# A change to a kernel

A Trainium2 kernel in raw Bass. Each change is traced through the code before it is run; then its result is given, and at the end why.

## The inputs

From the reference program:

~~~python
D_MODEL = 2048
BATCH = 1
SEQ = 256
DEPTH = 2
CHUNK = 64
N_MIXERS = 2
N_A = (DEPTH + N_MIXERS - 1) // N_MIXERS
N_B = DEPTH // N_MIXERS
NORM_EPS = 1e-6
SGU_BLOCK = 128
SGU_WIDTH = 2 * D_MODEL
SGU_GROUPS = 16
SGU_GROUP_DIM = SGU_WIDTH // SGU_GROUPS
MLA_HEADS = 16
Q_LORA_RANK = 448
KV_LORA_RANK = 512
QK_NOPE_DIM = 128
QK_ROPE_DIM = 64
V_HEAD_DIM = 128
MLA_WIDTH = MLA_HEADS * V_HEAD_DIM
ROPE_THETA = 10000.0
Q_BLOCK = 128
DEPTH_2 = 1
HG_HEADS = 8
HG_KDIM = 128
HG_VDIM = 128
HG_QF = HG_HEADS * HG_KDIM
HG_WIDTH = HG_HEADS * HG_VDIM
HG_CHUNK = 64
AT_HEADS = 16
AT_KV_HEADS = 2
AT_HEAD_DIM = 64
AT_GROUP = AT_HEADS // AT_KV_HEADS
AT_WIDTH = AT_HEADS * AT_HEAD_DIM
AT_KV_WIDTH = AT_KV_HEADS * AT_HEAD_DIM
WINDOW = 128
BLOCK = 128
D_FF = 4 * D_MODEL
EPS = 1e-6
SPLIT_SIZES = (HG_QF, HG_QF, HG_WIDTH, HG_WIDTH, AT_WIDTH, AT_KV_WIDTH, AT_KV_WIDTH, D_MODEL, D_MODEL)
D_IN = sum(SPLIT_SIZES)
_drawn_inputs = setup_inputs
def setup_inputs(seed=0):
    out = dict(first_inputs(seed))
    for name, value in second_inputs(seed + 1).items():
        if name != "x":
            out[name + "_2"] = value
    return out
def setup_inputs(seed=0):
    import zlib
    import numpy as np
    out = dict(_drawn_inputs(seed))
    spreads = {}
    factors = {'ada_b': 2.765,
     'sgu_norm_g': 5.411,
     'sgu_b_s': 4.506,
     'mla_q_norm_g': 7.779,
     'mla_kv_norm_g': 3.465,
     'q_norm_2': 3.831,
     'k_norm_2': 5.216,
     'sinks_2': 27.317}
    for name, (base, spread) in spreads.items():
        noise = np.random.default_rng([zlib.crc32(name.encode()), seed]).standard_normal(out[name].shape)
        drawn = base * np.exp(spread * noise) if base else spread * noise
        out[name] = __import__('jax').numpy.asarray(drawn.astype(out[name].dtype))
    for name, factor in factors.items():
        out[name] = (out[name] * factor).astype(out[name].dtype)
    return out
~~~

## The kernel

This version passes the check below. Parts that the changes do not touch are left out, as marked.

~~~python
from collections import namedtuple
from contextlib import ExitStack, contextmanager
import concourse.bass as bass
import numpy as np
from concourse import mybir
ALU = mybir.AluOpType
ACT = mybir.ActivationFunctionType
F32 = mybir.dt.float32
F32R = mybir.dt.float32r
BF16 = mybir.dt.bfloat16
U32 = mybir.dt.uint32
AX = mybir.AxisListType.X
P = 128
T = 2
S = 256
D = 2048
KT = D // P
W2 = 4096
NB = 512
EPS = 1e-6
# ... lines 21 to 24 left out
LAND = 96
# ... lines 26 to 28 left out
C_ID, C_TRI, C_ROPE, C_MASK, C_DIST, C_SLOPE, C_SIN, C_EVEN, C_END = 0, 128, 256, 512, 896, 1280, 1296, 1552, 1554
A_C, A_PRE, A_POST, A_MIX, A_FFN, A_KVG, A_ROWS = 0, 16, 48, 80, 96, 112, 116
B_ADA, B_BS, B_QG, B_ROWS = 0, 96, 112, 116
def constants():
# ... lines 33 to 53 left out
    def __init__(self, base=0):
        self.base, self.each, self.turn = base, 0, None
# ... lines 56 to 61 left out
        self.raw, self.chunk, self.acc, self.stg, self.tg, self.ada, self.nrm, self.dv, self.ac, self.po, self.head, self.swa, self.hg, self.sq, self.kept, self.bsq, self.sums, self.read, self.parts = self.by.values()
# ... lines 63 to 72 left out
        c.turn, c.base = None, start[k] + n_turns * c.each
# ... lines 74 to 130 left out
def ffn_plan():
# ... lines 132 to 135 left out
    for kind, c, b in FFN_UNITS:
# ... lines 137 to 141 left out
        for s in slabs:
# ... lines 143 to 145 left out
            landed[s] = LAND * times[k]
# ... lines 147 to 164 left out
def build(nc, d, out):
    ctx = ExitStack()
    with ctx:
        def sb(name, shape, dt=F32):
            return ctx.enter_context(nc.sbuf_tensor(name, shape, dt))
        def sem(name):
            return ctx.enter_context(nc.semaphore(name))
        cst = sb("cst", [P, C_END])
# ... lines 173 to 183 stand in the diff
        rows = sb("rows", [P, 272])
        ss, var, sd, rstd = (sb(k, [P, T]) for k in ("ss", "var", "sd", "rstd"))
        bss = sb("bss", [P, T, 4])
        xss = sb("xss", [P, T, 4])
        early = sb("early", [P, 1])
        cnt = sb("cnt", [P, T, 8, 6])
        agg, nmr = sb("agg", [P, 2 * T]), sb("nmr", [P, T])
        tick = sb("tick", [P, 1])
        a_hi = ctx.enter_context(nc.sbuf_tensor("a_hi", [P, KT, S], F32R, align_bytes=2 * CW))
        a_lo = ctx.enter_context(nc.sbuf_tensor("a_lo", [P, KT, S], F32R, align_bytes=2 * CW))
        hi = ctx.enter_context(nc.sbuf_tensor("hi", [P, CHUNKS, CW], F32R, align_bytes=2 * CW))
        lo = ctx.enter_context(nc.sbuf_tensor("lo", [P, CHUNKS, CW], F32R, align_bytes=2 * CW))
        x = sb("x", [P, T, D])
        v = sb("v", [P, T, W2])
        with nc.sbuf_tensor("y", [P, T, D], F32) as y:
# ... lines 199 to 201 left out
        raw = sb("raw", [P, RAWS, 2 * CW])
        stage = sb("stage", [P, T, NB])
        tf = sb("tf", [P, 2, NB])
        acc, acc_s, acc_b = sb("acc", [P, NB]), sb("acc_s", [P, NB]), sb("acc_b", [P, NB])
        with nc.sbuf_tensor("ws", [P, 16, P], F32) as ws, nc.sbuf_tensor("wt", [P, 16, P], F32) as wt, \
                nc.sbuf_tensor("gain", [P, W2], F32) as gain:
            xt = gain[:, :].rearrange("p (k s) -> p k s", k=KT)
        with ExitStack() as over:
# ... lines 210 to 224 left out
            nrm = ov("nrm", [P, 3, T, 18])
            w_nm, w_sum, w_es, w_rec = (ov(k, [P, T]) for k in ("w_nm", "w_sum", "w_es", "w_rec"))
            h_n = ov("h_n", [P, 3, T])
        b_hi = ctx.enter_context(nc.sbuf_tensor("b_hi", [P, KT, S], F32R, align_bytes=2 * CW))
        b_lo = ctx.enter_context(nc.sbuf_tensor("b_lo", [P, KT, S], F32R, align_bytes=2 * CW))
# ... lines 230 to 232 left out
        grow = v[:, 0, 0:D]
# ... lines 234 to 238 left out
        junk = stage[:, :, :].rearrange("p t n -> p (t n)").bitcast(BF16)
# ... lines 240 to 245 left out
        sums = cst[:, C_ROPE:C_SLOPE].rearrange("p (k s) -> p k s", k=4)
        first_kept, shared = acc_b[:, :], tf[:, 1, :]
        shared_12, shared_22 = acc[:, :], acc_s[:, :]
        ident = cst[:, C_ID:C_ID + P]
        tri = cst[:, C_TRI:C_TRI + P]
        ps = ctx.enter_context(nc.psum_tensor("ps", [P, 8, NB], F32))
# ... lines 252 to 259 stand in the diff
        t_turned, t_kept, t_hi, t_lo = (sem(k) for k in ("t_turned", "t_kept", "t_hi", "t_lo"))
        n_ss, n_var, n_sd, n_rstd, n_out = (sem(k) for k in ("n_ss", "n_var", "n_sd", "n_rstd", "n_out"))
        v_ready, ln_done, sp_turned, sp_kept, sp_mixed, vm_act, vm_vec = (sem(k) for k in ("v_ready", "ln_done", "sp_turned", "sp_kept", "sp_mixed", "vm_act", "vm_vec"))
        gain_cols, gate_turned, x_updated = sem("gain_cols"), sem("gate_turned"), sem("x_updated")
        dv_step, po_step = sem("dv_step"), sem("po_step")
        c_ready, kr_kept = sem("c_ready"), sem("kr_kept")
        m_qn_kept, m_kn_kept, m_v_kept, m_roped, m_scored, m_maxed, m_exped, m_turned, m_ptk, m_pv, m_rcp, m_out = (
            sem(k) for k in ("m_qn_kept", "m_kn_kept", "m_v_kept", "m_roped", "m_scored", "m_maxed", "m_exped", "m_turned", "m_ptk", "m_pv", "m_rcp", "m_out"))
        y_ready = sem("y_ready")
        q_cur, w_scored, w_maxed, w_exped, w_turned, w_ptk, w_pv, w_rcp, w_out = (
            sem(k) for k in ("q_cur", "w_scored", "w_maxed", "w_exped", "w_turned", "w_ptk", "w_pv", "w_rcp", "w_out"))
        h_in, h_fg, h_log, h_turned, h_cumk, h_diff, h_exp, h_prod, h_amm, h_am, h_ktk, h_upd, h_st, h_om, h_sq, h_v1, h_sd1, h_done = (
            sem(f"h_{k}") for k in ("in", "fg", "log", "turned", "cumk", "diff", "exp", "prod", "amm", "am", "ktk", "upd", "st", "om", "sq", "v1", "sd1", "done"))
        q_ss, q_sd, q_normed, q_turned, q_kept = (sem(k) for k in ("q_ss", "q_sd", "q_normed", "q_turned", "q_kept"))
        stored, ws_landed, ln_scaled = sem("stored"), sem("ws_landed"), sem("ln_scaled")
        vu_done = sem("vu_done")
        block_sq, gate_kept, y_gated = sem("block_sq"), sem("gate_kept"), sem("y_gated")
        gate_written, gate_landed = sem("gate_written"), sem("gate_landed")
        half_done, x_done = sem("half_done"), sem("x_done")
        xt_kept, rounded, scales, centred = sem("xt_kept"), sem("rounded"), sem("scales"), sem("centred")
        lb_diff, lb_exp, h_gn, h_kf = (sem(k) for k in ("lb_diff", "lb_exp", "h_gn", "h_kf"))
        wt_zero, h_a_zero = sem("wt_zero"), sem("h_a_zero")
        lb_ready = sem("lb_ready")
        w_mixed, x_mixed, x_mixed_hi, x_mixed_lo, p1_kept, up_relu = (
            sem(k) for k in ("w_mixed", "x_mixed", "x_mixed_hi", "x_mixed_lo", "p1_kept", "up_relu"))
        block = ctx.enter_context(nc.Block())
        def kslab(w, r, col, width=NB, kts=4):
            return w.rearrange("(k p) n -> p k n", p=P)[:, kts * r:kts * (r + 1), bass.ds(col, width)]
        def slab_read(sp, r):
            by_lo, count = LAST_READS[r]
            sp.wait_ge(lo_ready if by_lo else ada_read, count)
        def load(sp, n, *parts):
            k = n.raw.base % RAWS
            if n.raw.base >= RAWS:
                slab_read(sp, n.raw.base - RAWS)
            for place, source, adds in parts:
                sp.dma_start(place(raw[:, k, :]), source).then_inc(landed[k], adds)
            n.raw.base += 1
        def whole(kts=4, width=NB):
            return lambda s: s[:, 0:kts * width].rearrange("p (k n) -> p k n", k=kts)
        def sp_block(sp, n, w, col, k0=0, slabs=4, ada=None, half=0):
            for g in range(slabs):
                load(sp, n, (whole(), kslab(w, k0 + g, col), LAND))
                if ada is not None and g % 2:
                    load(sp, n, (whole(), kslab(ada[0], 2 * half + g // 2, ada[1]), LAND))
        def sp_pairs(sp, n, w, col, n_turns, k0=0, slabs=4, ada=None):
            for i in range(n_turns):
                for b in range(2):
                    a = None if ada is None else (ada[0], i * NB + ada[1])
                    sp_block(sp, n, w, i * (2 * NB) + (col + b * NB), k0, slabs, a, b)
# ... lines 310 to 320 stand in the diff
                (ra[A_FFN:A_FFN + 16], d["norm_ffn_2"].rearrange("a (r q) -> (a r) q", q=P)),
                (ra[A_KVG:A_KVG + 4], d["mla_kv_norm_g"].rearrange("a (r q) -> (a r) q", q=P)),
                (rb[B_ADA:B_ADA + 96], d["ada_b"].rearrange("a (r q) -> (a r) q", q=P)),
                (rb[B_BS:B_BS + 16], d["sgu_b_s"].rearrange("a g t -> (a g) t")),
                (rb[B_QG:B_QG + 4, 0:112], d["mla_q_norm_g"].rearrange("a (r q) -> (a r) q", q=112)),
            ]
# ... lines 327 to 341 stand in the diff
                    for b in range(4):
                        for g in range(4):
                            load(sp, n, (whole(), kslab(m, g, col + b * NB), LAND))
                            if g:
                                s = 3 * b + g - 1
                                sums = kslab(ada0, s, 9 * NB) if s < 4 else kslab(ada1, s % 4, (s // 4 - 1) * NB)
                                load(sp, n, (whole(), sums, LAND))
                elif j < 4:
                    sp_pairs(sp, n, m, col, 2, k0=k0, ada=(ada1, (2 * j - 2) * NB) if j else (ada0, 10 * NB))
            for b in range(4):
                for g in range(4):
                    load(sp, n, (whole(), kslab(wo, 4 + g, b * NB), LAND))
                    if g in ((1, 2) if b == 3 else (1, 3)):
                        load(sp, n, (whole(), kslab(ada1, 2 * (b % 2) + (1 if g > 1 else 0), (6 + b // 2) * NB), LAND))
            w = d["mla_w_in"][0]
            for g in range(8):
                if g < 4:
                    load(sp, n, (whole(), kslab(w, g, 448), LAND))
                else:
                    load(sp, n, (lambda s: whole()(s)[:, :, 0:448], kslab(w, g - 4, 0, 448), LAND))
            wk = w.rearrange("(k p) n -> p k n", p=P)
            load(sp, n, *((lambda s, q=q: whole(16, P)(s)[:, :, q * 32:(q + 1) * 32], wk[:, :, 960 + q // 2 * 32:992 + q // 2 * 32],
                           LAND - 48 if q == 3 else 16) for q in range(4)))
# ... lines 365 to 382 left out
            for r in range(len(chunks) // 2):
                parts = [p for e in range(2) for p in head_parts(*chunks[2 * r + e], e)]
                adds = [LAND - 16 * (len(parts) - 1)] + [16] * (len(parts) - 1)
                load(sp, n, *((place, source, add) for (place, source), add in zip(parts, adds)))
                if r % 2:
                    load(sp, n, (whole(), kslab(ada1, r // 2 % 4, (8 + r // 8) * NB), LAND))
            sp_pairs(sp, n, d["mla_w_out"][0], 0, 2)
            w = d["w_in_2"][0]
            for g in range(2):
                load(sp, n, (whole(8, 256), kslab(w, g, 5120, 256, 8), LAND))
            for b in range(2):
                sp_block(sp, n, w, 4096 + b * NB)
# ... lines 395 to 406 left out
            for slot, free, kind, c, b, s in FFN_LOADS:
# ... lines 408 to 416 left out
                sp.dma_start(to(raw[:, slot, :]), source).then_inc(landed[slot], LAND)
            o = out.rearrange("b (t p) n -> p (b t) n", p=P)
            for b in range(3):
                sp.wait_ge(stage_free, 2 + STAGED - 8 + 2 * (b + 1))
                sp.dma_start(o[:, :, b * NB:(b + 1) * NB], x[:, :, b * NB:(b + 1) * NB]).then_inc(stored, 16)
            for t, at in ((0, slice(D - NB, D)), (1, slice(D - NB, D - NB // 2))):
                sp.wait_ge(x_done, t + 1)
                sp.dma_start(o[:, t, at], x[:, t, at]).then_inc(stored, 16)
            sp.wait_ge(stored, 6 * 16)
# ... lines 426 to 457 left out
        def act_result(act, n, dst, func=ACT.Copy, aset=None, width=NB, normed=False):
            act.wait_ge(chunk_used, n.chunk.at(CHUNKS))
            if normed:
                act.wait_ge(n_rstd, n.nrm.base)
            for t in range(T):
# ... lines 463 to 466 left out
                nc.scalar.activation(to, ps[:, 2 * s + t, 0:width], func, scale=rstd[:, t:t + 1] if normed else 1.0).then_inc(acc_free, 1)
# ... lines 468 to 470 left out
        def mla_out(act, h):
            act.wait_ge(m_pv, 1 + h + 1)
            act.wait_ge(m_rcp, h + 1)
            for t in range(T):
                nc.scalar.activation(v[:, t, D + h * P:D + (h + 1) * P], ps[:, 5, t * P:(t + 1) * P], ACT.Copy,
                                     scale=m_rec[:, t:t + 1]).then_inc(m_out, 1)
# ... lines 477 to 493 left out
        def act_block_squares(act, n, src, b, waits=True):
            if waits:
                act.wait_ge(stage_free, 2 + n.stg.base)
            for t in range(T):
                act.wait_ge(block_sq, n.bsq.at(1))
                nc.scalar.activation(block_junk[:, t * NB:(t + 1) * NB], src[:, t, b * NB:(b + 1) * NB], ACT.Square,
                                     accum_out=bss[:, t, b:b + 1]).then_inc(block_sq, 1)
                n.bsq.base += 1
        def act_pairs_squared(act, n, dst, src, raws=8):
            with turns(act, n, 2, raw=raws, chunk=16, acc=4, stg=0 if dst else 4, bsq=4) as i:
                for b in range(2):
# ... lines 505 to 507 left out
                    for t in range(T):
# ... lines 509 to 513 left out
                        nc.scalar.activation(block_junk[:, t * NB:(t + 1) * NB], src[:, t, cols], ACT.Square,
                                             accum_out=bss[:, t, bass.ds(i * 2 + b, 1)]).then_inc(block_sq, 1)
                        n.bsq.base += 1
        def act_block_squared(act, n, b):
            cols = slice(b * NB, (b + 1) * NB)
            act_result(act, n, lambda t: y[:, t, cols])
            for t in range(T):
                act.wait_ge(acc_free, n.acc.at(3 + t))
                act.wait_ge(block_sq, n.bsq.at(1))
                nc.scalar.activation(gated_junk[:, t * NB:(t + 1) * NB], y[:, t, cols], ACT.Square,
                                     accum_out=bss[:, t, b:b + 1]).then_inc(block_sq, 1)
                n.bsq.base += 1
        def act_squares(act, n, src, ready=None):
            for t in range(T):
                if ready is not None:
                    act.wait_ge(x_updated, ready + t + 1)
                one = src(t)
                if n.sq.base or t:
                    act.wait_ge(n_ss, n.sq.base + t)
                nc.scalar.activation(junk[:, 0:one.shape[-1]], one, ACT.Square, accum_out=ss[:, t:t + 1]).then_inc(n_ss, 1)
            n.sq.base += 2
        def act_root(act, n):
            act.wait_ge(n_var, n.nrm.base + 1)
            if n.nrm.base:
                act.wait_ge(n_rstd, n.nrm.base)
            nc.scalar.activation(sd[:, :], var[:, :], ACT.Sqrt).then_inc(n_sd, 1)
            n.nrm.base += 1
# ... lines 541 to 558 left out
        def act_tile_root(act, n, t):
            act.wait_ge(n_var, n.nrm.base + 1)
            act.wait_ge(n_rstd, n.nrm.base)
            nc.scalar.activation(sd[:, t:t + 1], var[:, t:t + 1], ACT.Sqrt).then_inc(n_sd, 1)
            n.nrm.base += 1
        def act_tile_square(act, n, t, s):
            act.wait_ge(block_sq, n.bsq.at(1))
            act.wait_ge(n_ss, n.sq.base)
            nc.scalar.activation(tile_junk[:, 0:NB], ps[:, 2 * s + t, :], ACT.Square, accum_out=bss[:, t, 3:4]).then_inc(block_sq, 1)
            n.bsq.base += 1
        def act_x_square(act, n, t, b, updated):
            act.wait_ge(x_updated, updated)
            act.wait_ge(n_ss, n.sq.base - b % 2)
            nc.scalar.activation(tile_junk[:, b % 2 * NB:(b % 2 + 1) * NB], x[:, t, b * NB:(b + 1) * NB], ACT.Square, accum_out=xss[:, t, b:b + 1]).then_inc(n_ss, 1)
            n.sq.base += 1
        def act_pair(act, n, i, t, p, layer, rounds_only=False):
            act.wait_ge(t_turned, n.tg.base + 1)
            to = slice(t * P, (t + 1) * P)
            for e in range(0 if rounds_only else 2):
                k, bank = 2 * p + e, ps[:, 4 + i % 4, e * P:(e + 1) * P]
                if layer is None:
                    ins = nc.scalar.activation(a_hi[:, k, to], bank, ACT.Copy, scale=va[:, A_MIX + k:A_MIX + k + 1])
                else:
                    if i >= 4 and e == 0:
                        act.wait_ge(t_lo, n.tg.base - 3)
                    ins = nc.scalar.activation(turned_x[:, i % 4, e, :], bank, ACT.Identity,
                                               bias=mod[:, layer, k:k + 1], scale=hscale[:, k:k + 1])
# ... lines 586 to 593 left out
        def act_mixed_pair(act, n, up=None, between=None, late=None):
            place = FFN_PLACES[n.chunk.base]
            first = n.chunk.base
            def relu(t, second):
                one = v[:, t, up + second * NB:up + (second + 1) * NB]
                nc.scalar.activation(one, one, ACT.Relu, scale=rstd[:, t:t + 1]).then_inc(up_relu, 1)
            for s in range(PAIR):
# ... lines 601 to 608 left out
                if up is not None and s in (13, 14):
                    act.wait_ge(acc_free, n.acc.at(s - 8))
                    act.wait_ge(n_rstd, n.nrm.base)
# ... lines 612 to 619 left out
                    act.wait_ge(acc_free, done + t)
                    relu(t, 1)
            return None if up is None else second_block
        def act_sums(act, k, x_set):
            act.wait_ge(x_mixed, k)
            nc.scalar.activation(sum_hi[:, x_set, :, :], sums, ACT.Copy).then_inc(x_mixed_hi, 1)
# ... lines 626 to 638 stand in the diff
            for g in range(8):
                act.wait_ge(t_turned, g + 1)
                nc.scalar.activation(xt[:, 2 * g:2 * g + 2, :], ps[:, 3 + g % 2, :].rearrange("p (k s) -> p k s", k=2), ACT.Copy).then_inc(xt_kept, 1)
            def modulated(p):
                act.wait_ge(scales, p + 1)
                if p:
                    act.wait_ge(t_lo, 2 * p)
                for g in range(2 * p, 2 * p + 2):
                    for k in range(2 * g, 2 * g + 2):
                        ins = nc.scalar.activation(tf[:, g % 2, k % 2 * S:(k % 2 + 1) * S], xt[:, k, :], ACT.Identity,
                                                   bias=mod[:, 0, k:k + 1], scale=hscale[:, k:k + 1])
                    ins.then_inc(t_kept, 1)
                act_split(act, n, 2, a_hi[:, 4 * p:4 * p + 4, :], modulated=True, fresh=True)
            def scaled(k):
# ... lines 653 to 655 left out
                for t in range(T):
                    piece = v[:, t, g * NB:(g + 1) * NB]
                    nc.scalar.activation(piece, piece, ACT.Identity, bias=nmr[:, t:t + 1], scale=rstd[:, t:t + 1]).then_inc(ln_scaled, 1)
# ... lines 659 to 667 left out
            for p in range(PHASES):
                for j in range(PHASE_W):
# ... lines 670 to 672 left out
                    if p < 3 and j == 9:
                        modulated(p + 1)
                        if p == 2:
                            act.dma_start(gain[:, :], d["sgu_norm_g"][0].partition_broadcast(P)).then_inc(gain_landed, 16)
                    if p == 1 and j < 4:
                        place, name = [(rows[:, 0:128], "hg_norm_2"), (rows[:, 128:192], "q_norm_2"), (rows[:, 192:256], "k_norm_2"),
                                       (rows[:, 256:272], "sinks_2")][j]
                        act.dma_start(place, d[name][0].partition_broadcast(P)).then_inc(rows_landed, 16)
# ... lines 681 to 684 left out
                    if p == 3 and j:
                        gelu(j - 1)
                        if j == 9:
                            act_root(act, n)
                        if j == 11:
                            scaled(0)
            def biased(g):
                act.wait_ge(sp_mixed, 2 * SPATIAL.index(g) + 1)
                for e in range(2):
                    gg = 2 * g + e
                    ins = nc.scalar.activation(v[:, 0, gg * S:(gg + 1) * S], ps[:, 4, e * S:(e + 1) * S],
                                               ACT.Identity, bias=vb[:, B_BS + gg:B_BS + gg + 1])
# ... lines 697 to 714 left out
            for b, banks in enumerate((0, 2, 0)):
# ... lines 716 to 718 left out
                for t in range(T):
                    act.wait_ge(stage_free, n.stg.at(t + 1))
                    act.wait_ge(block_sq, n.bsq.at(1))
                    nc.scalar.activation(block_junk[:, t * NB:(t + 1) * NB], y[:, t, b * NB:(b + 1) * NB], ACT.Square,
                                         accum_out=bss[:, t, b:b + 1]).then_inc(block_sq, 1)
# ... lines 724 to 780 left out
            def exped(h):
                act.wait_ge(m_maxed, h + 1)
                for t in range(T):
                    c0, c1 = (0, P) if t == 0 else (P, 3 * P)
                    nc.scalar.activation(m_s[:, c0:c1], m_s[:, c0:c1], ACT.Exp, bias=m_max[:, t:t + 1],
                                         accum_out=m_sum[:, t:t + 1]).then_inc(m_exped, 1)
# ... lines 787 to 789 left out
            act.dma_start(lb, d["lb_logits_2"][0].partition_broadcast(P)).then_inc(rows_landed, 16)
# ... lines 791 to 876 left out
            def head_roots(k):
                h0, h1 = QK_HEADS[k]
                act.wait_ge(q_ss, k + 1)
                nc.scalar.activation(nrm[:, 1, :, h0:h1], nrm[:, 0, :, h0:h1], ACT.Sqrt).then_inc(q_sd, 1)
# ... lines 881 to 887 left out
            def mixed_turn(half, i, first=False, last=False):
                for e in range(2):
                    act_steps(act, n, 2)
                    act.wait_ge(w_maxed, n.swa.at(1))
                    for t in range(T):
                        c0, c1 = (0, P) if t == 0 else (P, 3 * P)
                        nc.scalar.activation(swa_s[:, c0:c1], swa_s[:, c0:c1], ACT.Exp, bias=w_nm[:, t:t + 1],
                                             accum_out=w_sum[:, t:t + 1]).then_inc(w_exped, 1)
                    nc.scalar.activation(w_es[:, :], w_nm[:, :], ACT.Exp,
                                         bias=rows[:, bass.ds(i * 2 + (256 + 8 * half + e), 1)]).then_inc(w_exped, 1)
# ... lines 898 to 900 left out
                    for t in range(T):
                        nc.scalar.activation(y[:, t, bass.ds(i * P + (1024 + half * 512 + e * 64), 64)],
                                             ps[:, 6, t * 64:(t + 1) * 64], ACT.Copy, scale=w_rec[:, t:t + 1]).then_inc(w_out, 1)
# ... lines 904 to 908 left out
                nc.scalar.activation(h_q[:, :, :], part(0), ACT.Silu).then_inc(h_in, 1)
                act.wait_ge(h_done, n.hg.at(1))
                nc.scalar.activation(h_gate[:, :, :], part(3), ACT.Silu).then_inc(h_in, 1)
# ... lines 912 to 920 left out
                nc.scalar.activation(h_e[:, 1, :], h_d[:, 0, :], ACT.Exp, scale=-1.0).then_inc(h_exp, 1)
                nc.scalar.activation(h_e[:, 2, :], h_cum[:, :], ACT.Exp).then_inc(h_exp, 1)
                nc.scalar.activation(h_e[:, 3, :], h_d[:, 1, :], ACT.Exp, scale=-1.0).then_inc(h_exp, 1)
# ... lines 924 to 928 left out
                for t in range(T):
                    nc.scalar.activation(h_junk[:, t, :], ps[:, 5, t * P:(t + 1) * P], ACT.Square,
                                         accum_out=h_n[:, 0, t:t + 1]).then_inc(h_sq, 1)
                act.wait_ge(h_v1, n.hg.at(1))
                nc.scalar.activation(h_n[:, 1, :], h_n[:, 0, :], ACT.Sqrt).then_inc(h_sd1, 1)
# ... lines 934 to 949 left out
            gained = lambda g: act_split(act, n, 1, b_hi[:, 2 * g:2 * g + 2, :], fresh=True,
                                         scale=lambda k: va[:, A_FFN + 2 * g + k:A_FFN + 2 * g + k + 1])
# ... lines 952 to 1041 left out
        def ada_sum(dve, n, a, out=acc, chains=(ps[:, 6, :], acc_b[:, :])):
            k = n.raw.base % RAWS
            here = LAND * (n.raw.base // RAWS + 1)
            if n.raw.turn is not None:
                here = n.raw.turn * (LAND // RAWS * n.raw.each) + here
            dve.wait_ge(landed[k], here)
            for j in range(4):
                w, c = raw[:, k, j * NB:(j + 1) * NB], cond[:, 4 * a + j:4 * a + j + 1]
                to = chains[j % 2]
                if a or j >= 2:
                    dve.wait_ge(ada_read, n.read.at(-1))
                    ins = nc.vector.scalar_tensor_tensor(out=out[:, :] if a == j == 3 else to, in0=w, scalar=c, in1=to, op0=ALU.mult, op1=ALU.add)
                else:
                    if n.sums.base:
                        dve.wait_ge(ada_acc, n.sums.at())
                    ins = nc.vector.tensor_scalar(to, w, c, None, ALU.mult)
                ins.then_inc(ada_read, 1)
                n.read.base += 1
            if a == 3:
                dve.wait_ge(ada_read, n.read.at())
                nc.vector.tensor_tensor(out[:, :], chains[0], out[:, :], ALU.add).then_inc(ada_acc, 1)
                n.sums.base += 1
            n.raw.base += 1
# ... lines 1065 to 1091 left out
        def dve_root(dve, n, width):
            nc.vector.tensor_scalar(var[:, :], ss[:, :], 1.0 / width, EPS, ALU.mult, ALU.add).then_inc(n_var, 1)
            dve.wait_ge(n_sd, n.nrm.base + 1)
            nc.vector.reciprocal(rstd[:, :], sd[:, :]).then_inc(n_rstd, 1)
            n.nrm.base += 1
            dve.wait_ge(n_rstd, n.nrm.base)
        def dve_norm(dve, n, width):
            n.sq.base += 2
            dve.wait_ge(n_ss, n.sq.base)
# ... lines 1101 to 1151 left out
        def norm_x(dve, n):
            dve_norm(dve, n, D)
            for t in range(T):
                nc.vector.tensor_scalar(y[:, t, :], x[:, t, :], rstd[:, t:t + 1], None, ALU.mult).then_inc(n_out, 1)
# ... lines 1156 to 1176 left out
        def dve_tile_ss(dve, n, t, squares):
            then(dve, n, nc.vector.tensor_reduce(ss[:, t:t + 1], squares[:, t:t + 1, :], AX, ALU.add))
            nc.vector.tensor_scalar(var[:, t:t + 1], ss[:, t:t + 1], 1.0 / D, EPS, ALU.mult, ALU.add).then_inc(n_var, 1)
        def dve_tile_rstd(dve, n, t):
            dve.wait_ge(n_sd, n.nrm.base + 1)
            nc.vector.reciprocal(rstd[:, t:t + 1], sd[:, t:t + 1]).then_inc(n_rstd, 1)
            n.nrm.base += 1
            dve.wait_ge(n_rstd, n.nrm.base)
# ... lines 1185 to 1192 left out
        def dve_x_normal(dve, t, b):
            at = slice(b * NB, (b + 1) * NB)
            nc.vector.tensor_scalar(y[:, t, at], x[:, t, at], rstd[:, t:t + 1], None, ALU.mult).then_inc(n_out, 1)
# ... lines 1196 to 1203 left out
        def dve_pair(dve, n, i, t, p, layer):
            dve.wait_ge(t_hi, n.tg.base + 1)
            to = slice(t * P, (t + 1) * P)
            if layer is None:
                for e in range(2):
                    k = 2 * p + e
                    ins = nc.vector.scalar_tensor_tensor(out=a_lo[:, k, to], in0=ps[:, 4 + i % 4, e * P:(e + 1) * P],
                                                         scalar=va[:, A_MIX + k:A_MIX + k + 1], in1=a_hi[:, k, to].bitcast(F32),
# ... lines 1212 to 1260 left out
        def keep_gate(dve, layer):
            dve.wait_ge(gate_turned, layer + 1)
            nc.vector.tensor_copy(gate_t[:, :], ps[0:KT, 6 + layer, 0:P]).then_inc(gate_kept, 1)
        def gate_cols(dve, n, layer):
            nc.vector.tensor_tensor(gpost[:, :], mod[:, layer, 32:48], va[:, A_POST + 16 * layer:A_POST + 16 * layer + 16],
                                    ALU.mult).then_inc(gain_cols, 1)
# ... lines 1267 to 1287 stand in the diff
            ada_sum(dve, n, 3, acc_s, early)
            def modulated(p):
                dve.wait_ge(ada_kept, 1 + n.ada.base)
                k4, c4 = slice(4 * p, 4 * p + 4), slice(16 + 4 * p, 20 + 4 * p)
                nc.vector.tensor_tensor(mod[:, 0, k4], mod[:, 0, k4], vb[:, B_ADA + 4 * p:B_ADA + 4 * p + 4], ALU.add)
                then(dve, n, nc.vector.tensor_tensor(mod[:, 0, c4], mod[:, 0, c4], vb[:, B_ADA + 16 + 4 * p:B_ADA + 20 + 4 * p], ALU.add))
                nc.vector.scalar_tensor_tensor(out=hscale[:, k4], in0=mod[:, 0, c4], scalar=1.0,
                                               in1=va[:, A_PRE + 4 * p:A_PRE + 4 * p + 4], op0=ALU.add, op1=ALU.mult).then_inc(scales, 1)
# ... lines 1296 to 1306 left out
            def phase_sum(m):
                j = m % PHASE_W
                if m < FIRST and j < (PHASE_A if m < FIRST - PHASE_W else LAST_A):
                    ada_sum(dve, n, j % 4, (acc, acc_s)[j // 4], early)
# ... lines 1311 to 1317 left out
            for p in range(PHASES):
                for j in range(PHASE_W):
# ... lines 1320 to 1342 left out
                    if p == 3 and j == 9:
# ... lines 1344 to 1347 left out
                        nc.vector.tensor_scalar(var[:, :], agg[:, :].rearrange("p (t k) -> p t k", k=2)[:, :, 1], 1.0, EPS, ALU.mult, ALU.add).then_inc(n_var, 1)
                    if p == 3 and j == 10:
                        dve.wait_ge(n_sd, n.nrm.base + 1)
                        nc.vector.reciprocal(rstd[:, :], sd[:, :]).then_inc(n_rstd, 1)
                        n.nrm.base += 1
                        dve.wait_ge(n_rstd, n.nrm.base)
                        nc.vector.scalar_tensor_tensor(out=nmr[:, :], in0=agg[:, :].rearrange("p (t k) -> p t k", k=2)[:, :, 0], scalar=-1.0,
                                                       in1=rstd[:, :], op0=ALU.mult, op1=ALU.mult).then_inc(centred, 1)
# ... lines 1356 to 1422 left out
            dve.wait_ge(n_ss, n.sq.base)
# ... lines 1424 to 1448 left out
            n.sq.base += 4
            dve.wait_ge(n_ss, n.sq.base)
# ... lines 1451 to 1460 left out
            cq = [v[:, t, D:D + 448] for t in range(T)]
            ckv = [v[:, t, D + 448:D + 960] for t in range(T)]
# ... lines 1463 to 1465 left out
            for t in range(T):
                nc.vector.tensor_scalar(ckv[t], ckv[t], rstd[:, t:t + 1], None, ALU.mult).then_inc(c_ready, 1)
            dve_steps(dve, n, 6)
            dve_split(dve, n, 2, b_hi[:, 4:8, :], b_lo[:, 4:8, :], scale=lambda k: va[:, A_KVG + k:A_KVG + k + 1])
# ... lines 1470 to 1473 left out
            for t in range(T):
                nc.vector.tensor_scalar(cq[t], cq[t], rstd[:, t:t + 1], None, ALU.mult).then_inc(c_ready, 1)
            dve_steps(dve, n, 1)
            def rotate(bank, c0, to, signal):
                first, second, sin = slice(0, 64), slice(64, P), slice(C_SIN, C_SIN + S)
                nc.vector.tensor_tensor(m_t, ps[:, bank, c0:c0 + S], cst[:, C_ROPE:C_ROPE + S], ALU.mult)
                nc.vector.tensor_tensor(m_t2[first], ps[second, bank, c0:c0 + S], cst[second, sin], ALU.mult)
                then(dve, n, nc.vector.tensor_tensor(m_t2[second], ps[first, bank, c0:c0 + S], cst[first, sin], ALU.mult))
                nc.vector.tensor_tensor(to, m_t, m_t2, ALU.add).then_inc(signal, 1)
            def keys_rotated():
                rotate(6, 0, m_kr, kr_kept)
                dve.wait_ge(kr_kept, 1)
                nc.vector.tensor_scalar(m_kr_odd, m_kr, cst[:, C_EVEN + 1:C_EVEN + 2], None, ALU.mult).then_inc(kr_kept, 1)
                nc.vector.tensor_scalar(m_kr, m_kr, cst[:, C_EVEN:C_EVEN + 1], None, ALU.mult).then_inc(kr_kept, 1)
            def masked(h):
                dve.wait_ge(m_scored, h + 1)
                then(dve, n, nc.vector.scalar_tensor_tensor(out=m_s, in0=ps[:, 6, 0:384], scalar=MLA_SCALE,
                     in1=cst[:, C_MASK:C_MASK + 384], op0=ALU.mult, op1=ALU.add))
# ... lines 1492 to 1494 left out
            def turned(h):
                dve.wait_ge(m_exped, 2 * (h + 1))
                nc.vector.reciprocal(m_rec, m_sum).then_inc(m_rcp, 1)
                dve.wait_ge(m_turned, h + 1)
                nc.vector.tensor_copy(m_pt, ps[:, 7, 0:384]).then_inc(m_ptk, 1)
            def ada_due():
                done = n.chunk.base + AHEAD - HEADS_C
# ... lines 1502 to 1507 stand in the diff
            dve_steps(dve, n, 1)
            ada_due()
            dve_split(dve, n, 2, b_hi, b_lo, 112, scale=lambda k: vb[0:112, B_QG + k:B_QG + k + 1])
            for k in range(4):
                dve_steps(dve, n, 1)
# ... lines 1513 to 1570 left out
            dve.wait_ge(rows_landed, 80)
# ... lines 1572 to 1599 left out
            dve.wait_ge(n_ss, n.sq.base)
# ... lines 1601 to 1621 left out
            dve.wait_ge(n_ss, n.sq.base)
# ... lines 1623 to 1633 left out
            def head_squares(k, evicted=None):
                h0, h1 = QK_HEADS[k]
                dve.wait_ge(acc_free, n.acc.base + 4 if evicted is None else evicted)
                sq = v[:, :, W2 - NB:W2 - NB + 64 * (h1 - h0)]
# ... lines 1638 to 1641 left out
                nc.vector.tensor_scalar(nrm[:, 0, :, h0:h1], nrm[:, 0, :, h0:h1], 1.0 / 64, EPS, ALU.mult, ALU.add).then_inc(q_ss, 1)
# ... lines 1643 to 1688 left out
            def mixed_turn(half, i, first=False, last=False):
                for e in range(2):
# ... lines 1691 to 1702 left out
                    nc.vector.reciprocal(w_rec[:, :], w_sum[:, :]).then_inc(w_rcp, 1)
# ... lines 1704 to 1737 left out
                nc.vector.tensor_scalar(h_n[:, 0, :], h_n[:, 0, :], 1.0 / P, EPS, ALU.mult, ALU.add).then_inc(h_v1, 1)
# ... lines 1739 to 1762 left out
            gained = lambda g: dve_split(dve, n, 1, b_hi[:, 2 * g:2 * g + 2, :], b_lo[:, 2 * g:2 * g + 2, :],
                                         scale=lambda k: va[:, A_FFN + 2 * g + k:A_FFN + 2 * g + k + 1])
# ... lines 1765 to 1790 left out
            for c in range(4):
                for p in range(2):
# ... lines 1793 to 1795 left out
                    dve_mixed_pair(dve, n, c % 2 * D + p * 2 * NB, between)
# ... lines 1797 to 1807 left out
            for t, c0, c1 in ((0, 0, NB), (1, 0, NB // 2), (1, NB // 2, NB)):
# ... lines 1809 to 1812 left out
                at = slice(D - NB + c0, D - NB + c1)
# ... lines 1814 to 1828 left out
        def _(pool):
            n = Counts()
            pool.sem_inc(chunk_used, CHUNKS)
            pool.sem_inc(acc_free, 4)
            pool.sem_inc(stage_free, 2)
            for first in (ada_kept, m_pv, h_done, w_scored):
                pool.sem_inc(first, 1)
            pool.sem_inc(m_out, 2)
            pool.sem_inc(block_sq, 2)
# ... lines 1838 to 1844 stand in the diff
                g = SPATIAL[k]
                for t in range(T):
# ... lines 1847 to 1853 stand in the diff
                pool.wait_ge(quarters_ready, k - 1)
                tt(quarter, quarter, ident[:, 32 * k:32 * k + 32], ALU.add).then_inc(quarters_ready, 1)
            pool.wait_ge(quarters_ready, 3)
            for k in (1, 2, 3):
                ins = nc.gpsimd.tensor_copy(quarters[:, 32 * k:32 * k + 32], quarter)
            ins.then_inc(quarters_ready, 1)
            n.acc.base = 2 * PHASE_W
            for p in range(1, PHASES):
                for j in range(PHASE_W):
                    place = lambda t: v[:, t, j * NB:(j + 1) * NB] if j < 8 else y[:, t, (j - 8) * NB:(j - 7) * NB]
                    pool_take(pool, n, lambda t: tt(place(t), place(t), stage[:, t, :], ALU.add))
                    if p == 3 and j == 10:
                        pool.wait_ge(gain_landed, 16)
# ... lines 1867 to 1880 left out
            for k in range(2):
                pool_pairs(pool, n, 2, lambda t, at: tt(v[:, t, at(D)], v[:, t, at(D)], stage[:, t, :], ALU.mult))
# ... lines 1883 to 1902 left out
            for g in range(4):
                pool.wait_ge(acc_free, n.acc.at(6))
                pool.wait_ge(m_out, 2 + 8 * (g + 1))
                for t in range(T):
                    o = v[:, t, D + g * NB:D + (g + 1) * NB]
# ... lines 1908 to 2051 left out
        def pe_ada(pe, n, acc=acc, bank=7, at=0, summed=None):
# ... lines 2053 to 2077 left out
        def pe_group(pe, n, src, g, sem, count, bank=4):
            pe.wait_ge(sem, count)
# ... lines 2080 to 2085 left out
        def pe_blocks_turning(pe, n, x2, src, ready, stays=False):
            for b in range(4):
                def group(e, b=b):
# ... lines 2089 to 2092 left out
                    for e2 in range(2):
                        for t in range(T):
                            ins = nc.tensor.transpose(ps[:, 4 + n.tg.base % 2, e2 * S + t * P:e2 * S + (t + 1) * P], src(t, 2 * g + e2), ident)
# ... lines 2096 to 2124 left out
        def pe_pair(pe, n, i, t, p, normal, free, freed):
# ... lines 2126 to 2128 left out
            for e in range(2):
                k = 2 * p + e
                ins = nc.tensor.transpose(ps[:, 4 + i % 4, e * P:(e + 1) * P], y[:, t, k * P:(k + 1) * P], ident)
            ins.then_inc(t_turned, 1)
            n.tg.base += 1
        def pe_gate_turned(pe, layer):
            pe.wait_ge(gain_cols, layer + 1)
            if layer:
                pe.wait_ge(gate_kept, layer)
            nc.tensor.transpose(ps[0:KT, 6 + layer, 0:P], gpost[:, :], ident).then_inc(gate_turned, 1)
        def cols(buf, k0=0):
            return lambda t, k: buf[:, t, k0 + k * P:k0 + (k + 1) * P]
        @block.tensor
        def _(pe):
# ... lines 2143 to 2149 stand in the diff
            pe.wait_ge(n_out, 2)
            for g in range(8):
                if g >= 2:
                    pe.wait_ge(xt_kept, g - 1)
                for k in range(2 * g, 2 * g + 2):
                    for t in range(T):
                        ins = nc.tensor.transpose(ps[:, 3 + g % 2, k % 2 * S + t * P:k % 2 * S + (t + 1) * P], y[:, t, k * P:(k + 1) * P], ident)
                ins.then_inc(t_turned, 1)
            def unread(bank, k):
                for _ in range(k):
                    mm(ps[:, bank, 0:P], ident, ident, start=True, stop=True)
# ... lines 2161 to 2164 left out
            for p in range(PHASES):
# ... lines 2166 to 2168 left out
                for j in range(PHASE_W):
# ... lines 2170 to 2172 left out
                    if p == 1 and j % 2 == 0 and j < 8:
# ... lines 2174 to 2178 left out
                        for e in range(4):
                            ins = nc.tensor.transpose(ps[:, 4, e * P:(e + 1) * P], ws[:, 4 * q + e, :], ident)
# ... lines 2181 to 2199 left out
            pe_blocks_turning(pe, n, B, cols(v, D), PARTIAL + 16, stays=True)
# ... lines 2201 to 2388 left out
            def mixed_turn(half, last=False):
# ... lines 2390 to 2395 left out
                def w_turn():
                    pe.wait_ge(w_exped, 3 * n.swa.at() + 2)
                    for k in range(3):
                        ins = nc.tensor.transpose(ps[:, 5, k * P:(k + 1) * P], swa_s[:, k * P:(k + 1) * P], ident)
# ... lines 2400 to 2410 left out
                def h_turns():
# ... lines 2412 to 2414 left out
                    for a, c0 in ((h_q, 0), (h_k, S)):
                        for t in range(T):
                            nc.tensor.transpose(ps[:, 4, c0 + t * P:c0 + (t + 1) * P], a[:, t, :], ident)
# ... lines 2418 to 2420 left out
                def h_pairs():
# ... lines 2422 to 2425 left out
                    for t in range(T):
                        ins = nc.tensor.transpose(ps[:, 7, t * P:(t + 1) * P], h_e[:, 3, t * P:(t + 1) * P], ident)
# ... lines 2428 to 2441 left out
                            mm(o, h_a[:, t, 64 * j:64 * j + 64], h_v[:, t, :], start=True, stop=(c == 0))
                            if c:
                                ins = mm(o, h_cum[:, 64 * c:64 * c + 64], h_s[:, c - 1, :], start=False, stop=True)
                    ins.then_inc(h_om, 1)
                extra = {1: h_turns, 3: h_pairs, 4: h_states, 5: h_outputs}
                if last:
# ... lines 2448 to 2453 stand in the diff
            heads_turned(3, 5)
            with turns(pe, n, 3, chunk=16, acc=4, swa=2, hg=1):
                mixed_turn(1)
            heads0 = n.tg.base
            mixed_turn(1, True)
            def attention_turned(g):
# ... lines 2460 to 2482 left out
            ffn = lambda c: lambda t, k: v[:, t, c % 2 * D + k * P:c % 2 * D + (k + 1) * P]
            def hidden(c, ready, g):
                pe.wait_ge(stage_free, 2 + BEFORE_FFN + ready + 2 * (g // 2 + 1))
                pe.wait_ge(t_lo, n.tg.base - 1)
                for e in range(2):
                    for t in range(T):
                        ins = nc.tensor.transpose(ps[:, 4 + n.tg.base % 2, e * S + t * P:e * S + (t + 1) * P], ffn(c)(t, 2 * g + e), ident)
# ... lines 2490 to 2507 left out
INPUTS = ["x", "c", "ada_w", "ada_b", "pre_g", "post_g", "sgu_w_in", "sgu_norm_g", "sgu_w_s", "sgu_b_s", "sgu_w_out",
# ... lines 2509 to 2525 left out
~~~

## The check

Each version is built for the chip and then run in the instruction-level simulator with its race detector on. The run must end, and the outputs must be finite and agree with the reference within bounds. A version can fail by a data race, a semaphore race, a deadlock, NaN or inf, wrong values, a read of memory that it has not written, or a refusal by the build. The simulator fills memory that was never written with NaN and refuses most reads of bytes that still belong to an earlier tile.

## Change 1, to the kernel above

~~~diff
--- before.py
+++ after.py
@@ -173,11 +173,13 @@
         va, vb = sb("va", [P, A_ROWS]), sb("vb", [P, B_ROWS])
         mod = sb("mod", [P, 2, 48])
         cond = sb("cond", [P, KT])
+        c_rows = sb("c_rows", [KT, P])
         hscale = sb("hscale", [P, KT])
         gpost = sb("gpost", [P, KT])
         gate_t = sb("gate_t", [KT, P])
         gate_out = nc.dram_tensor("gate_out", (2, KT, P), F32, kind="Internal").ap()
         ones = sb("ones", [P, 1])
+        eps = sb("eps", [P, 1])
         acc_t = sb("acc_t", [P, 16, 32])
         parts = sb("parts", [P, 15 * 16])
         quarters = sb("quarters", [P, P])
@@ -252,8 +254,10 @@
         landed = [sem(f"raw_landed{k}") for k in range(RAWS)]
         hi_ready, lo_ready, chunk_used = (sem(k) for k in ("hi_ready", "lo_ready", "chunk_used"))
         acc_free, stage_free = sem("acc_free"), sem("stage_free")
-        small_landed, x_landed, gain_landed, rows_landed = (sem(k) for k in ("small_landed", "x_landed", "gain_landed", "rows_landed"))
+        small_landed, gain_landed, rows_landed = (sem(k) for k in ("small_landed", "gain_landed", "rows_landed"))
+        x_landed = [sem(f"x_landed{t}") for t in range(T)]
         set_up = sem("set_up")
+        c_landed, c_turned, cst_landed = sem("c_landed"), sem("c_turned"), sem("cst_landed")
         vec_turned, vec_kept, cond_ready = sem("vec_turned"), sem("vec_kept"), sem("cond_ready")
         ada_read, ada_acc, ada_summed, ada_kept = sem("ada_read"), sem("ada_acc"), sem("ada_summed"), sem("ada_kept")
         acc_turned, ada_parted, quarters_ready = sem("acc_turned"), sem("ada_parted"), sem("quarters_ready")
@@ -310,11 +314,16 @@
         @block.sync
         def _(sp):
             n = Counts()
+            sp.dma_start(c_rows[:, :], d["c"].rearrange("a (r q) -> (a r) q", q=P)).then_inc(c_landed, 16)
+            sp.dma_start(ident, d["constants"][:, C_ID:C_ID + P]).then_inc(c_landed, 16)
+            ada0, ada1 = d["ada_w"][0], d["ada_w"][1]
+            for a in range(4):
+                load(sp, n, (whole(), kslab(ada0, a, 0), LAND))
+                if 1 <= a <= T:
+                    sp.dma_start(x[:, a - 1, :], d["x"][0, (a - 1) * P:a * P, :]).then_inc(x_landed[a - 1], 16)
             sp.wait_ge(set_up, 2)
-            sp.dma_start(cst[:, :], d["constants"]).then_inc(small_landed, 16)
             ra, rb = tf[:, 0, 0:P], tf[:, 0, P:2 * P]
             small = [
-                (ra[A_C:A_C + 16], d["c"].rearrange("a (r q) -> (a r) q", q=P)),
                 (ra[A_PRE:A_PRE + 32], d["pre_g"].rearrange("a (r q) -> (a r) q", q=P)),
                 (ra[A_POST:A_POST + 32], d["post_g"].rearrange("a (r q) -> (a r) q", q=P)),
                 (ra[A_MIX:A_MIX + 16], d["norm_mix_2"].rearrange("a (r q) -> (a r) q", q=P)),
@@ -327,15 +336,16 @@
             for place, source in small:
                 sp.dma_start(place, source).then_inc(small_landed, 16)
             w = d["sgu_w_in"][0]
-            ada0, ada1 = d["ada_w"][0], d["ada_w"][1]
-            for a in range(8):
-                load(sp, n, (whole(), kslab(ada0, a % 4, a // 4 * 4 * NB), LAND))
+            for a in range(4):
+                load(sp, n, (whole(), kslab(ada0, a, 4 * NB), LAND))
             for p in range(PHASES):
                 for j in range(PHASE_W):
                     load(sp, n, (whole(), kslab(w, p, W2 + j * NB if j < 8 else (j - 8) * NB), LAND))
                     if j < (PHASE_A if p < 3 else LAST_A):
                         col = p + 1 + j // 4 * 4 if p < 3 else 8
                         load(sp, n, (whole(), kslab(ada0, j % 4, col * NB), LAND))
+                    if p == 0 and j == 2:
+                        sp.dma_start(cst[:, C_TRI:C_END], d["constants"][:, C_TRI:C_END]).then_inc(cst_landed, 16)
             wo = d["sgu_w_out"][0]
             for j, (m, col, k0) in enumerate(((w, 2 * W2, 0), (w, D, 0), (w, 2 * W2 + D, 0), (wo, 0, 0), (wo, 0, 4))):
                 if j == 1:
@@ -626,13 +636,18 @@
         @block.scalar
         def _(act):
             n = Counts()
+            act.wait_ge(c_turned, 1)
+            nc.scalar.activation(cond[:, :], ps[:, 7, 0:KT], ACT.Silu).then_inc(cond_ready, 1)
             for t in range(T):
-                act.dma_start(x[:, t, :], d["x"][0, t * P:(t + 1) * P, :]).then_inc(x_landed, 16)
-            act.wait_ge(vec_kept, 1)
-            nc.scalar.activation(cond[:, :], va[:, A_C:A_C + KT], ACT.Silu).then_inc(cond_ready, 1)
-            act.wait_ge(x_landed, 32)
-            act_squares(act, n, lambda t: x[:, t, :])
-            act_root(act, n)
+                act.wait_ge(x_landed[t], 16)
+                if t:
+                    act.wait_ge(n_ss, t)
+                nc.scalar.activation(junk, x[:, t, :], ACT.Square, accum_out=ss[:, t:t + 1]).then_inc(n_ss, 1)
+            n.sq.base += 2
+            act.wait_ge(n_ss, n.sq.base)
+            act.wait_ge(set_up, 3)
+            nc.scalar.activation(sd[:, :], ss[:, :], ACT.Sqrt, scale=1.0 / D, bias=eps[:, :]).then_inc(n_sd, 1)
+            n.nrm.base += 1
             act.wait_ge(n_rstd, n.nrm.base)
             for t in range(T):
                 nc.scalar.activation(y[:, t, :], x[:, t, :], ACT.Copy, scale=rstd[:, t:t + 1]).then_inc(n_out, 1)
@@ -1267,21 +1282,18 @@
         @block.vector
         def _(dve):
             n = Counts()
+            dve.wait_ge(cond_ready, 1)
+            early = (ps[:, 6, :], ps[:, 5, :])
+            ada_sum(dve, n, 0, acc, early)
+            for a in range(1, 4):
+                ada_sum(dve, n, a, acc, early)
+            n.sq.base += 2
+            dve.wait_ge(n_sd, n.nrm.base + 1)
+            nc.vector.reciprocal(rstd[:, :], sd[:, :]).then_inc(n_rstd, 1)
+            n.nrm.base += 1
             dve.wait_ge(vec_turned, 1)
             nc.vector.tensor_copy(va[:, :], ps[:, 4, 0:A_ROWS]).then_inc(vec_kept, 1)
             nc.vector.tensor_copy(vb[:, :], ps[:, 4, P:P + B_ROWS]).then_inc(vec_kept, 1)
-            dve.wait_ge(cond_ready, 1)
-            early = (ps[:, 6, :], ps[:, 5, :])
-            ada_sum(dve, n, 0, acc, early)
-            n.sq.base += 2
-            dve.wait_ge(n_ss, n.sq.base)
-            nc.vector.tensor_scalar(var[:, :], ss[:, :], 1.0 / D, EPS, ALU.mult, ALU.add).then_inc(n_var, 1)
-            ada_sum(dve, n, 1, acc, early)
-            dve.wait_ge(n_sd, n.nrm.base + 1)
-            nc.vector.reciprocal(rstd[:, :], sd[:, :]).then_inc(n_rstd, 1)
-            n.nrm.base += 1
-            ada_sum(dve, n, 2, acc, early)
-            ada_sum(dve, n, 3, acc, early)
             for a in range(3):
                 ada_sum(dve, n, a, acc_s, early)
             ada_keep(dve, n, 0, 0)
@@ -1502,6 +1514,7 @@
                 if done % 4 == 0:
                     ada_sum(dve, n, done // 4 % 4 - 1 if done % 16 else 3, acc, (acc_s[:, :], acc_b[:, :]))
             dve.wait_ge(chunk_used, n.chunk.base + CHUNKS)
+            dve.wait_ge(cst_landed, 16)
             keys_rotated()
             dve_steps(dve, n, 1)
             ada_due()
@@ -1838,7 +1851,9 @@
             pool.sem_inc(w_out, 2)
             nc.gpsimd.memset(tf[:, :, :], 0.0).then_inc(set_up, 1)
             nc.gpsimd.memset(ones[:, :], 1.0).then_inc(set_up, 1)
-            pool.wait_ge(set_up, 2)
+            nc.gpsimd.memset(eps[:, :], EPS).then_inc(set_up, 1)
+            pool.sem_inc(n_var, 1)
+            pool.wait_ge(set_up, 3)
             nc.gpsimd.memset(wt[64:128, :, 0:64], 0.0).then_inc(wt_zero, 1)
             pool.wait_ge(wt_zero, 1)
             def gained(k):
@@ -1847,7 +1862,7 @@
                     pool.wait_ge(ln_scaled, 2 * k + t + 1)
                     piece = v[:, t, g * NB:(g + 1) * NB]
                     tt(piece, piece, gain[:, g * NB:(g + 1) * NB], ALU.mult).then_inc(ln_done, 1)
-            pool.wait_ge(small_landed, 160)
+            pool.wait_ge(c_landed, 32)
             quarter = quarters[:, 0:32]
             tt(quarter, ident[:, 0:32], ident[:, 32:64], ALU.add).then_inc(quarters_ready, 1)
             for k in (2, 3):
@@ -2143,7 +2158,9 @@
             n = Counts()
             mm = nc.tensor.matmul
             A, B = (a_hi, a_lo), (b_hi, b_lo)
-            pe.wait_ge(small_landed, 160)
+            pe.wait_ge(c_landed, 32)
+            nc.tensor.transpose(ps[:, 7, 0:KT], c_rows[:, :], cst[0:KT, C_ID:C_ID + KT]).then_inc(c_turned, 1)
+            pe.wait_ge(small_landed, 128)
             nc.tensor.transpose(ps[:, 4, 0:A_ROWS], tf[0:A_ROWS, 0, 0:P], cst[0:A_ROWS, C_ID:C_ID + A_ROWS])
             nc.tensor.transpose(ps[:, 4, P:P + B_ROWS], tf[0:B_ROWS, 0, P:2 * P], cst[0:B_ROWS, C_ID:C_ID + B_ROWS]).then_inc(vec_turned, 1)
             pe.wait_ge(vec_kept, 2)
@@ -2448,6 +2465,7 @@
                     extra[6] = all_heads_turned
                 pe_block(pe, n, A, extra=extra)
                 n.hg.base += 1
+            pe.wait_ge(cst_landed, 16)
             mixed_turn(0)
             with turns(pe, n, 3, chunk=16, acc=4, swa=2, hg=1):
                 mixed_turn(0)
~~~

### Trace

1. The hunks, in order.
 - Allocations: `c_rows` [16,128] F32 (512 B per partition) and `eps` [P,1] (4 B) are added.
 - Semaphores: `x_landed` becomes a list of two. `c_landed`, `c_turned` and `cst_landed` are new.
 - Sync: `c` and `ident` load first, then four ada slabs with `x` between them, then `set_up` and eight small rows. The second four ada slabs follow. `cst[:, C_TRI:C_END]` loads at p 0, j 2.
 - Scalar: Silu reads `ps[:, 7, 0:16]`. Squares run per tile, and Sqrt reads `ss` with scale 1/D and bias `eps`.
 - Vector: four sums, the reciprocal, then the `va`/`vb` copies. A `cst_landed` wait stands before `keys_rotated()`.
 - Pool: a third memset, `sem_inc(n_var, 1)`, `set_up` at 3, and `c_landed` at 32.
 - Tensor: a transpose of `c_rows` into bank 7, `small_landed` at 128, and a `cst_landed` wait before `mixed_turn(0)`.

2. Space. Does the extra 516 B push anything over?
 - The tensors before `a_hi` total, in bytes: 6216 (`cst`), 928 (`va`, `vb`), 384, 64, 128, 512, 4, 2048, 960, 512, 1088, 32, 64, 4, 384, 24, 4. That is 13356.
 - A slab is 4*512 = 2048 floats. If that fills the 2*CW row, CW is 1024 and `a_hi` aligns to 2048 B.
 - 13356 and 13872 both round to 14336. Padding the small tensors to 32 B gives about 13.6 KB before and 14.15 KB after, still under 14336.
 - With an aligned base the gap absorbs the growth. CHUNKS and RAWS are left out, so a grand total cannot be formed.

3. Small-row count. The old wait was 160 for `cst` plus nine rows. The list now holds PRE, POST, MIX, FFN, KVG, ADA, BS and QG, eight DMAs, so 8*16 = 128. All must land to meet it, which suits the rule that only full DMA increments mean data landed (the Trainium skill, DMA: Bandwidth & Descriptors). Rows A_C 0..15 of `tf` are no longer loaded, but the `tf` memset wrote zero there, so the transpose of `tf[0:A_ROWS]` reads written bytes. The printed user of `va[:, A_C...]`, the old Silu, is gone.

4. `set_up`. Sync waits for 2 while three Pool memsets increment. Could `ones` and `eps` meet 2 before `tf` is done? ScalarE, VectorE and GpSimd queues are strict FIFO by the PSUM page. The GPSIMD page warns that its cores are not a barrier between instructions, but an instruction completes only when all eight have finished, and each core takes its share of `tf` before the later memsets. The third completion therefore cannot stand in for the first. Scalar's 3 needs all of them, including `eps`.

5. The path of `c`. `c_landed` gets 16 from `c_rows` and 16 from `ident`, and both readers wait for 32. The transpose takes 16 partitions with the identity block `cst[0:KT, C_ID:C_ID + KT]` and gives [128,16] F32 in PSUM, which is legal. Scalar waits `c_turned` 1, reads bank 7 and signals `cond_ready`. Vector waits for it before the first sum. The next Tensor instructions write bank 4, not 7. `pe_ada` uses bank 7 by default, but consumes sums made after `cond_ready`. Tensor's main work also stands behind `vec_kept` 2 and `n_out` 2, both later than the Silu.

6. First RMS norm.
 - t=0: `x_landed[0]` 16, Square into `ss[:, 0:1]`, `n_ss` 1.
 - t=1: `x_landed[1]` 16 and `n_ss` 1 before `junk` is rewritten, then `n_ss` 2.
 - Scalar waits 2 before Sqrt reads `ss`, which settles the same-engine read.
 - `junk` is 1024 floats seen as 2048 bf16, equal to D.
 - sqrt(ss/D + EPS) equals the old value.
 - Vector waits `n_sd` 1, writes `rstd` and raises `n_rstd` to 1. Scalar waits 1 before writing `y`.
 - Vector's dropped `n_ss` wait only guarded its own read of `ss`, which is gone. `n.sq.base` still becomes 2.

7. `n_var`. Vector's first increment is removed. Pool's priming gives 1, and the layer norm at p 3, j 9 adds 1. `act_root` with `n.nrm.base` 1 waits for 2, so both are required, and Vector's following increment comes after `n_sd` answers. `var` is first written at that layer norm, before its Sqrt reads it.

8. Can the start deadlock?
 - Sync loads slabs 0, 1, `x` tile 0, 2, `x` tile 1, 3 before `set_up`. If a small RAWS made one wait, it would need only Vector sums, which need `c` and earlier slabs and never `x`.
 - Vector then stops at `n_sd`, which needs `x`, already issued. It next stops at `vec_turned`, which needs the small rows.
 - Those need only `set_up`, and precede slabs 4 to 7. No cycle closes.
 - Slab order is still 0..7, so the `LAST_READS` order and the `landed` values are unchanged.

9. Moved copies of `va` and `vb`. Which waits protect later reads, now that Scalar no longer waits `vec_kept`? Tensor waits `vec_kept` 2 before its turning and later ada work. `modulated` on Vector waits `ada_kept`, downstream of that work. Scalar's `hscale` read follows `scales`, and its `vb` read in `biased` follows `sp_mixed`, raised by Tensor's later work. Scalar overwrites `tf` only after `scales` and `t_turned`, both later than the vector transposes. DVE chains use banks 5 and 6 while Tensor transposes into 4, so they cannot collide.

10. Tail of `cst`. The DMA writes columns 128..1553 and `ident` is 0..127, so early identity readers touch disjoint bytes. Vector waits `cst_landed` before `rotate` reads ROPE and SIN; EVEN and MASK reads follow. Tensor waits before `mixed_turn(0)`, where the `tri` work would stand. Scalar reads `sums` after `x_mixed`, and Vector must already have passed its wait before it writes that space. Is there an earlier reader of `tri`, for the spatial weights? `wt[64:128, :, 0:64]` is zeroed by memset, which does that masking without `tri`; the copies are left out. Pool's printed reads are of `ident`, covered by `c_landed` 32.

11. `x_landed` as a list. Its printed waits index it. Later users of `x` follow `n_ss`, `n_rstd` or `n_out`. `x` is a dedicated tensor, so issuing its loads from Sync without a prior wait overwrites nothing live.

12. Weighing. No printed line gives a fault. The riskiest new access is the late-loaded `cst` tail, closed on Vector by `dve.wait_ge(cst_landed, 16)` and on Tensor by `pe.wait_ge(cst_landed, 16)`. The remaining doubt is an unseen early reader or tight space. The forecast is that the version passes.

Verdict before the run: it passes the check (chance of passing: 86 in 100).

### Result

The version passed the check. It also gave the right result on a Trainium2 chip.

## Why change 1 passed

A near version failed with a data race:

~~~text
RaceCondition: Single-core race (core 0)
WRITE(ps) without proper synchronization with prior op WRITE(ps) which is DVE instruction #3, but this WRITE is only synchronized with DVE instructions through #2.
Prior Instruction I-5563 : DVE TensorScalarPtr wait:S[ada_read]>=1 out=[dt.float32@ps_set+3072:[[4096, 128], [1, 512]]] in=[dt.float32@raw_set+1024:[[8192, 128], [1, 512]], dt.float32@cond_set+2:[[16, 128], [1, 1]], dt.float32@ps_set+3072:[[4096, 128], [1, 512]]] op0=AluOpType.mult reverse0=False op1=AluOpType.add reverse1=False apply_transpose=False is_tensor_scalar_addr=False is_scalar_tensor_tensor=True is_tensor_tensor_scan=False negate_second_output=False  update:S[ada_read]++1
[cut]
~~~

From that version to this one:

~~~diff
--- before.py
+++ after.py
@@ -1286,5 +1286,5 @@
             early = (ps[:, 6, :], ps[:, 5, :])
             ada_sum(dve, n, 0, acc, early)
-            for a in range(4):
+            for a in range(1, 4):
                 ada_sum(dve, n, a, acc, early)
             n.sq.base += 2
~~~

The fragile place is the moved block of four sums on Vector. All four alternate between the chains `ps[:, 6, :]` and `ps[:, 5, :]`, and each read-modify-write must follow the write two instructions earlier. In `ada_sum` the line `dve.wait_ge(ada_read, n.read.at(-1))` does this, but only under `if a or j >= 2`. With `a` 0 and `j` 0 or 1 the chain is started afresh by `tensor_scalar`, and its only guard, on `ada_acc`, is skipped while `n.sums.base` is 0.

The passing version calls `a` 0 once and then `range(1, 4)`. At `a` 1, `j` 0, `n.read.base` is 4, so the wait is for 3 and covers the third instruction, the last writer of bank 6.

The near version used `range(4)`, so `a` 0 ran twice. The message names the prior op: DVE #3, out `ps_set+3072` (6 * 512, bank 6), raw offset 1024 and cond column 2, so `a` 0, `j` 2, with `ada_read` at 1. The following `j` 3 waits for 2, which is why Vector is synchronised only through #2. The cut message does not name the later write; it is likely the repeated `a` 0, `j` 0, which overwrites bank 6 with no wait. The deciding rule, that a later write must be synchronised with the earlier DVE write, comes from the message; that the later write is on Vector too, and that it has no wait, comes from the code and the one-line difference.

The trace in hindsight. The forecast was right. Steps 3, 6, 7 and 8 hold the main handshakes: 8 * 16 = 128 for the small rows, `n_ss` 2 before Sqrt, `n_var` 1 + 1 = 2, and loads issued ahead of `set_up`. The byte sum of 13356 recounts correctly. The weak point is an omission: step 9 separates the chain banks from Tensor's bank 4, but no step runs `ada_sum` across the moved calls or tests its `ada_read` waits, where the near version broke. Step 10 rested on left-out lines for readers of `tri` and for the writer of `sums`, and step 2 could not form the grand total. The pass settles those doubts for the simulator, and the correct chip result agrees.

To carry over. When calls that accumulate into shared chains are moved or their loop is rewritten, list the index each call receives and check that the restarting index, whose branch skips the ordering wait, occurs only where an earlier wait covers the last write to that chain.
